# A change to a kernel

A Trainium2 kernel in raw Bass. Each change is traced through the code before it is run; then its result is given, and at the end why.

## The inputs

From the reference program:

~~~python
D_MODEL = 1024
BATCH = 1
SEQ = 256
DEPTH = 1
A_HEADS = 8
A_HEAD_DIM = 64
A_WIDTH = A_HEADS * A_HEAD_DIM
MOBA_BLOCK = 256
MOBA_TOPK = 3
MOBA_QCHUNK = 128
M_HEADS = 4
M_HEAD_DIM = 128
M_WIDTH = M_HEADS * M_HEAD_DIM
M_CONV = 4
M_CHUNK = 64
N_EXPERTS = 32
TOP_K = 4
D_FF = 1024
SWIGLU_LIMIT = 7.0
SWIGLU_ALPHA = 1.702
MOE_BLOCK = 256
ROPE_THETA = 10000.0
EPS = 1e-6
NEG = -1e30
IN_SIZES = (A_WIDTH, A_WIDTH, A_WIDTH, M_WIDTH, M_WIDTH, M_WIDTH, M_WIDTH, M_HEADS, M_HEADS, D_MODEL, D_MODEL)
IN_SPLITS = tuple(sum(IN_SIZES[:i + 1]) for i in range(len(IN_SIZES) - 1))
IN_COLS = sum(IN_SIZES)
kernel_name = 'hybrid_moba_mlstm_moe_block'
_drawn_inputs = setup_inputs
def setup_inputs(seed: int = 0) -> dict:
    key = jax.random.key(seed)
    ks = jax.random.split(key, 18)
    f32 = jnp.float32
    L = DEPTH
    def nrm(k, shape, scale):
        return jax.random.normal(k, shape, f32) * scale
    return {
        'x': nrm(ks[0], (BATCH, SEQ, D_MODEL), 1.0),
        'norm_mix_w': 1.0 + nrm(ks[1], (L, D_MODEL), 0.02),
        'w_in': nrm(ks[2], (L, D_MODEL, IN_COLS), D_MODEL ** -0.5),
        'm_conv_w': nrm(ks[3], (L, M_CONV, 2 * M_WIDTH), M_CONV ** -0.5),
        'm_conv_b': nrm(ks[4], (L, 2 * M_WIDTH), 0.01),
        'm_gate_bias': jnp.concatenate([nrm(ks[5], (L, M_HEADS), 0.1),
                                        3.0 + 3.0 * jax.random.uniform(ks[6], (L, M_HEADS), f32)], axis=-1),
        'm_head_norm_w': 1.0 + nrm(ks[7], (L, M_WIDTH), 0.02),
        'w_branch': nrm(ks[8], (L, A_WIDTH + M_WIDTH, D_MODEL), A_WIDTH ** -0.5),
        'w_out': nrm(ks[9], (L, D_MODEL, D_MODEL), D_MODEL ** -0.5),
        'norm_ffn_w': 1.0 + nrm(ks[10], (L, D_MODEL), 0.02),
        'w_router': nrm(ks[11], (L, D_MODEL, N_EXPERTS), D_MODEL ** -0.5),
        'b_router': nrm(ks[12], (L, N_EXPERTS), 0.01),
        'w_mlp1': nrm(ks[13], (L, N_EXPERTS, D_MODEL, 2 * D_FF), D_MODEL ** -0.5),
        'b_mlp1': nrm(ks[14], (L, N_EXPERTS, 2 * D_FF), 0.01),
        'w_mlp2': nrm(ks[15], (L, N_EXPERTS, D_FF, D_MODEL), D_FF ** -0.5),
        'b_mlp2': nrm(ks[16], (L, N_EXPERTS, D_MODEL), 0.01),
        'norm_final_w': 1.0 + nrm(ks[17], (D_MODEL,), 0.02),
    }
def setup_inputs(seed=0):
    import zlib
    import numpy as np
    out = dict(_drawn_inputs(seed))
    spreads = {}
    factors = {'m_conv_b': 3.531,
     'm_head_norm_w': 2.82,
     'b_mlp1': 8.0,
     'b_mlp2': 8.0,
     'norm_final_w': 2.869}
    for name, (base, spread) in spreads.items():
        noise = np.random.default_rng([zlib.crc32(name.encode()), seed]).standard_normal(out[name].shape)
        drawn = base * np.exp(spread * noise) if base else spread * noise
        out[name] = __import__('jax').numpy.asarray(drawn.astype(out[name].dtype))
    for name, factor in factors.items():
        out[name] = (out[name] * factor).astype(out[name].dtype)
    return out
~~~

## The kernel

This version passes the check below. Parts that the changes do not touch are left out, as marked.

~~~python
from contextlib import ExitStack
import numpy as np
import concourse.bass as bass
from concourse import mybir
F32 = mybir.dt.float32
I32 = mybir.dt.int32
ALU = mybir.AluOpType
ACT = mybir.ActivationFunctionType
AX = mybir.AxisListType.X
P = 128
S = 256
TT = S // P
D = 1024
KB = D // P
AH, ADH = 8, 64
MH, MDH = 4, 128
# ... lines 17 to 19 left out
E = 32
TOPK = 4
FF = 1024
C = 64
# ... lines 24 to 28 left out
N = 512
# ... lines 30 to 39 left out
ITEMS = E + S * TOPK // C
# ... lines 41 to 43 left out
K_MASK, K_MASKT, K_LOWER, K_ONES = 320, 448, 576, 704
K_IOTA, K_SEL, K_END = 832, 1088, 1600
# ... lines 46 to 64 left out
def build(nc, x, norm_mix_w, w_in, m_conv_w, m_conv_b, m_gate_bias, m_head_norm_w, w_branch, w_out,
          norm_ffn_w, w_router, b_router, w_mlp1, b_mlp1, w_mlp2, b_mlp2, norm_final_w, table, out):
    with ExitStack() as ctx:
        def sb(name, shape, dt=F32):
            return ctx.enter_context(nc.sbuf_tensor(name, shape, dt))
        def sem(name):
            return ctx.enter_context(nc.semaphore(name))
        ring = sb("ring", [P, RING, SLOT])
        cst = sb("cst", [P, K_END])
        xs = sb("xs", [P, TT, D])
        xn = sb("xn", [P, TT, D])
        xnT = sb("xnT", [P, KB, S])
        rows = sb("rows", [60, P])
        cols = sb("cols", [P, 60])
        gbias = sb("gbias", [MH, 2])
        wgate = sb("wgate", [P, KB, 2 * MH])
        wr = sb("wr", [P, KB, E])
        brt = sb("brt", [P, E])
# ... lines 83 to 88 stand in the diff
        vaug = sb("vaug", [P, TT, MH, MDH + 1])
        av = sb("av", [P, TT, AW])
        smo = sb("smo", [P, TT, MW])
        sga = sb("sga", [P, TT, D])
        sgm = sb("sgm", [P, TT, D])
        hm = sb("hm", [P, TT, MH, MDH])
        dn = sb("dn", [P, MH, 3, TT])
        hs = sb("hs", [P, 4, TT, MH])
        qk = sb("qk", [P, 2, TT, AW])
        rt = sb("rt", [P, 2, AW])
        am = sb("am", [P, AH, 4, TT])
        qkT = xn[:, :, :].rearrange("p a (b s) -> p (a b) s", s=S)
# ... lines 101 to 111 left out
        mgT = xnT
        lg = sb("lg", [P, TT, 6, E])
        mx8 = sb("mx8", [P, TT, 16])
        pos = sb("pos", [P, TT, E + 1])
        gate = sb("gate", [P, TT, E + 1])
        gateT = sb("gateT", [E, S])
        cnt = sb("cnt", [1, 5, E])
        first_item = sb("first_item", [1, E + 2], I32)
        item_expert = sb("item_expert", [1, ITEMS + 1], I32)
# ... lines 121 to 127 stand in the diff
        sig = moe2[:, 0:N]
        actT = moe2[:, N:2 * N].rearrange("p (j c) -> p j c", j=4)
        yw = moe2[:, 2 * N:3 * N]
        oneh = hm[:, :, 0, 0:C]
        gated = hm[:, :, 1, :]
        gatedT = smo[:, 0, 0:S]
        B = [ctx.enter_context(nc.psum_tensor(f"bank{i}", [P, N], F32)) for i in range(8)]
        s_wffn = sem("norm_ffn_w_in")
        s_x, s_cst, s_small, s_small2 = sem("x_in"), sem("constants_in"), sem("small_in"), sem("late_small_in")
        landed = [sem(f"slot{i}_landed") for i in range(RING)]
        slots_used = sem("slots_used")
        sumsq, meansq, root, rstd = sem("sumsq"), sem("meansq"), sem("root"), sem("rstd")
        xn_ready = sem("xn_ready")
        rows_turned, cols_ready = sem("rows_turned"), sem("cols_ready")
        xT_turned, xT_even, xT_odd = sem("xT_turned"), sem("xT_even"), sem("xT_odd")
        gates_done, grow, gexp = sem("gates_done"), sem("gate_rows"), sem("gate_exp")
        pads = sem("pads")
        taken = {n: sem(f"taken_{n}") for n in SLICES}
        conv, silu_sig, silu = sem("conv"), sem("silu_sigmoid"), sem("silu")
        mbc, gcols, gcols_act, diag, wexp = sem("m_broadcast"), sem("gate_cols"), sem("gate_cols_exp"), sem("diag"), sem("w_exp")
        mqk_done, wqk, mpv, mden, mh = sem("m_qk"), sem("w_times_qk"), sem("m_pv"), sem("m_den"), sem("m_h")
        hnorm, hroot, ym = sem("head_norm"), sem("head_root"), sem("y_m")
        rope = sem("rope")
        qkT_turned, qkT_ready = sem("qkT_turned"), sem("qkT_ready")
        scored, masked, smax, nsmax = sem("scored"), sem("masked"), sem("score_max"), sem("neg_max")
        probs, psum_r, pnorm = sem("probs"), sem("prob_recip"), sem("prob_normed")
        p_turned, pT_ready, apv, yaT_ready = sem("p_turned"), sem("pT_ready"), sem("a_pv"), sem("yaT_ready")
        ym_turned, ymT_ready = sem("ym_turned"), sem("ymT_ready")
        branched, gated_br, merged = sem("branched"), sem("gated_branch"), sem("merged")
        mg_turned, mgT_ready, mixed, resid = sem("merged_turned"), sem("mergedT_ready"), sem("mixed"), sem("resid")
        logits_done, router = sem("logits_done"), sem("router")
        rexp = sem("router_exp")
# ... lines 160 to 172 stand in the diff
        def wcol(i):
            return cols[:, i:i + 1]
        NORM_MIX, NORM_FFN, CONV_W, CONV_B, HEAD_W = 0, 8, 16, 48, 56
# ... lines 176 to 179 left out
        def wslice(n):
            return slab(2 * n, 2).rearrange("p a (k n) -> p (a k) n", n=N)
# ... lines 182 to 186 left out
        def _(sp):
            sp.dma_start(xs[:, :, :], x[0].rearrange("(t p) d -> p t d", p=P)).then_inc(s_x, 16)
            sp.dma_start(cst[:, :], table[:, :]).then_inc(s_cst, 16)
            sp.wait_ge(s_small, 16 * 8)
            for n, name in enumerate(SLICES):
                if 2 * n >= RING:
                    sp.wait_ge(slots_used, 2 * n + 2 - RING)
                src = w_in2[:, COL[name]:COL[name] + N].rearrange("(k p) n -> p k n", p=P)
# ... lines 195 to 213 left out
            sp.wait_ge(tabled, 1)
# ... lines 215 to 219 left out
        def _(pool):
# ... lines 221 to 224 left out
            pool.wait_ge(tabled, 1)
            with pool.Fori(1, E) as e:
                before = pool.value_load(first_item[0:1, bass.ds(e, 1)], min_val=1, max_val=ITEMS - 1)
                pool.wait_ge(b1_free, before)
                pool.dma_start(b1row, b_mlp1[0, bass.ds(e, 1), :]).then_inc(b1_in, 16)
        @block.scalar
        def _(act):
# ... lines 232 to 236 left out
            for g in range(2):
                act.dma_start(gbias[:, g:g + 1], m_gate_bias[0, g * MH:(g + 1) * MH].rearrange("(h a) -> h a", a=1))\
                   .then_inc(s_small, 16)
            act.dma_start(wgate[:, :, :], w_in2[:, O_MI:O_MI + 2 * MH].rearrange("(k p) n -> p k n", p=P))\
# ... lines 241 to 246 stand in the diff
            def take(name, outs, func=ACT.Copy):
                n = SLICES.index(name)
                act.wait_ge(slots_used, 2 * n + 2)
                for j in range(2):
                    src = B[2 * (n % 2) + j][:, :]
                    dst = outs(j)
# ... lines 253 to 258 stand in the diff
                act.wait_ge(xT_turned, k // 2 + 1)
                nc.scalar.activation(xnT[:, k, :], B[4 + k // 2][:, (k % 2) * S:(k % 2 + 1) * S], ACT.Copy,
                                     scale=wcol(NORM_MIX + k)).then_inc(xT_odd, 1)
            act.wait_ge(grow, 3)
            nc.scalar.activation(gr[:, 3, :], gr[:, 2, :], ACT.Exp, scale=-1.0).then_inc(gexp, 1)
            act.wait_ge(grow, 4)
            nc.scalar.activation(gr[:, 3, :], gr[:, 3, :], ACT.Ln).then_inc(gexp, 1)
# ... lines 266 to 274 left out
            nc.scalar.activation(gcol[:, 1, :, :], B[6][:, 8:16].rearrange("p (t h) -> p t h", t=TT), ACT.Exp)\
              .then_inc(gcols_act, 1)
            act.wait_ge(diag, 1)
            for h in range(MH):
                off = B[4 + h // 2][:, (h % 2) * S + P:(h % 2) * S + 2 * P]
                for b, (src, s0) in enumerate(((dg[:, 2 * h, :], 0), (off, 0), (dg[:, 2 * h + 1, :], 1))):
                    nc.scalar.activation(wm[:, h, b, :], src, ACT.Exp, bias=gcol[:, 0, s0, h:h + 1]).then_inc(wexp, 1)
# ... lines 282 to 284 left out
            nc.scalar.activation(hs[:, 2, :, :], hs[:, 1, :, :], ACT.Sqrt).then_inc(hroot, 1)
            def softmax(h):
# ... lines 287 to 289 left out
                for t in range(TT):
                    lo, hi = (0, P) if t == 0 else (P, 3 * P)
                    nc.scalar.activation(ps[:, h % 4, lo:hi], B[4 + h % 4][:, lo:hi], ACT.Exp,
                                         bias=am[:, h, 1, t:t + 1], scale=ADH ** -0.5,
                                         accum_out=am[:, h, 2, t:t + 1]).then_inc(probs, 1)
            for h in range(4):
                softmax(h)
            take("ga0", lambda j: sga[:, j, 0:N], ACT.Sigmoid)
            take("ga1", lambda j: sga[:, j, N:D], ACT.Sigmoid)
            act.wait_ge(rope, 2 * TT)
            act.dma_start(b2, b_mlp2[0]).then_inc(s_small2, 16)
            for h in range(4, AH):
                softmax(h)
            take("gm0", lambda j: sgm[:, j, 0:N], ACT.Sigmoid)
            take("gm1", lambda j: sgm[:, j, N:D], ACT.Sigmoid)
            act.wait_ge(ym, 3)
            act.dma_start(wffn, norm_ffn_w[0:1, :].broadcast_to([P, D])).then_inc(s_wffn, 16)
            act.wait_ge(apv, 4)
            act.dma_start(wfin, norm_final_w.rearrange("(a d) -> a d", a=1).broadcast_to([P, D]))\
               .then_inc(s_small2, 16)
            for t in range(TT):
                for b in range(2):
                    act.wait_ge(mg_turned, 2 * t + b + 1)
# ... lines 313 to 330 stand in the diff
                act.wait_ge(glu_ready, i + 1)
                nc.scalar.activation(sig, glu, ACT.Sigmoid, scale=ALPHA).then_inc(sig_ready, 1)
                take_xg(i + 2)
                act.wait_ge(turned_b, i + 1)
                nc.scalar.activation(actT[:, 2:4, :], B[4][:, 0:2 * P].rearrange("p (j c) -> p j c", j=2), ACT.Copy)\
# ... lines 336 to 341 stand in the diff
                act.dma_start(out[0, t * P:(t + 1) * P, :], xn[:, t, :]).then_inc(out_sem, 16)
        @block.tensor
        def _(pe):
            mm = nc.tensor.matmul
            def turn(i):
                pe.wait_ge(xn_ready, TT * (i + 1))
                for k in range(KB):
                    for t in range(TT):
                        last = nc.tensor.transpose(B[4 + k // 2][:, (k % 2) * S + t * P:(k % 2) * S + (t + 1) * P],
                                                   xn[:, t, k * P:(k + 1) * P], ident)
                    if k % 2:
                        last.then_inc(xT_turned, 1)
            def project(n):
# ... lines 355 to 363 stand in the diff
                    if n < 2:
                        for f in range(2):
                            for k in range(KB):
                                last = mm(bank[:, f * S:(f + 1) * S], w[:, k, (2 * j + f) * P:(2 * j + f + 1) * P],
                                          xnT[:, k, :], start=(k == 0), stop=(k == KB - 1))
                    else:
                        for k in range(KB):
                            last = mm(bank[:, :], xnT[:, k, j * P:(j + 1) * P], w[:, k, :],
                                      start=(k == 0), stop=(k == KB - 1))
                last.then_inc(slots_used, 2)
            pe.wait_ge(s_cst, 16)
            pe.wait_ge(s_small, 16 * 8)
            nc.tensor.transpose(B[0][:, 0:60], rows[:, :], ident[0:60, 0:60]).then_inc(rows_turned, 1)
            turn(0)
# ... lines 378 to 389 stand in the diff
                mm(B[4 + h // 2][:, (h % 2) * S:(h % 2 + 1) * S], cst[0:MH, K_SEL + P * h:K_SEL + P * (h + 1)],
                   gr[:, 6, :], start=True, stop=True).then_inc(mbc, 1)
            for g, row in enumerate((5, 7)):
                for t in range(TT):
                    last = nc.tensor.transpose(B[6][:, 8 * g + MH * t:8 * g + MH * (t + 1)],
                                               gr[:, row, t * P:(t + 1) * P], ident[0:MH, 0:MH])
            last.then_inc(mbc, 1)
            project(2)
            project(3)
            pe.wait_ge(silu, 2 * MH)
            for h in range(MH):
# ... lines 401 to 403 left out
                mm(B[4 + h][:, 0:S], mqk[:, MH + h, 0:P], mqk[:, h, :], start=True, stop=True)
                mm(B[4 + h][:, S:S + P], mqk[:, MH + h, P:S], mqk[:, h, P:S], start=True, stop=True)\
                    .then_inc(mqk_done, 1)
            project(4)
            pe.wait_ge(taken["mv"], 2)
            for h in range(MH):
# ... lines 410 to 413 left out
                mm(o[:, S:S + MDH + 1], wm[:, h, 2, :], vaug[:, 1, h, :], start=False, stop=True).then_inc(mpv, 1)
# ... lines 415 to 424 left out
            def scores(h):
# ... lines 426 to 431 left out
                mm(o[:, P:3 * P], q[:, P:S], k[:, :], start=True, stop=True).then_inc(scored, 1)
# ... lines 433 to 498 left out
            for t in range(TT):
                for k in range(KB):
                    if k % 4 == 0:
                        pe.wait_ge(merged, 2 * t + k // 4 + 1)
                    last = nc.tensor.transpose(B[4 + 2 * t + k // 4][:, (k % 4) * P:(k % 4 + 1) * P],
                                               mg[:, t, k * P:(k + 1) * P], ident)
# ... lines 505 to 509 left out
            for c in range(2 * TT):
                t, n = c // 2, c % 2
                pe.wait_ge(mgT_ready, 2 * (t + 1))
                for k in range(KB):
                    last = mm(B[c][:, :], mgT[:, k, t * P:(t + 1) * P], wblock(Q_OUT, k)[:, n * N:(n + 1) * N],
                              start=(k == 0), stop=(k == KB - 1))
# ... lines 516 to 520 left out
            pe.wait_ge(s_small2, 16 * 4)
            pe.wait_ge(xT_even, 6)
            pe.wait_ge(xT_odd, 6)
            for t in range(TT):
                for k in range(KB):
# ... lines 526 to 532 stand in the diff
            mm(B[5][0:1, 0:E], ones[:, 0:1], sel[1], start=False, stop=True).then_inc(counted, 1)
# ... lines 534 to 578 stand in the diff
                        last = mm(B[4 + u][g * C:(g + 1) * C, :], ones[0:1, 0:C],
# ... lines 580 to 597 stand in the diff
                                               actv[:, j * P:(j + 1) * P], ident)
                    if j == 1:
                        last.then_inc(turned_a, 1)
                last.then_inc(turned_b, 1)
                for j in range(4):
# ... lines 603 to 609 stand in the diff
                    for h in range(2):
                        for g in range(2):
                            last = mm(B[7][g * C:(g + 1) * C, :], actT[:, j, h * C:(h + 1) * C],
# ... lines 613 to 634 stand in the diff
            dve.wait_ge(rows_turned, 1)
            v.tensor_copy(cols[:, :], B[0][:, 0:60]).then_inc(cols_ready, 1)
            dve.wait_ge(cols_ready, 1)
            for k in (0, 1, 4, 5):
                dve.wait_ge(xT_turned, k // 2 + 1)
                v.tensor_scalar(xnT[:, k, :], B[4 + k // 2][:, (k % 2) * S:(k % 2 + 1) * S], wcol(NORM_MIX + k),
# ... lines 641 to 647 stand in the diff
            dve.wait_ge(gexp, 1)
            v.tensor_scalar(gr[:, 3, :], gr[:, 3, :], 1.0, None, ALU.add).then_inc(grow, 1)
            dve.wait_ge(gexp, 2)
            v.scalar_tensor_tensor(out=gr[:, 4, :], in0=gr[:, 1, :], scalar=0.0, in1=gr[:, 3, :],
                                   op0=ALU.min, op1=ALU.subtract).then_inc(grow, 1)
            dve.wait_ge(grow, 5)
            v.tensor_tensor_scan(gr[:, 2, :], gr[:, 4, :], gr[:, 4, :], 0.0, ALU.add, ALU.bypass).then_inc(grow, 1)
            dve.wait_ge(grow, 6)
            v.tensor_tensor(gr[:, 5, :], gr[:, 0, :], gr[:, 2, :], ALU.subtract).then_inc(grow, 1)
            dve.wait_ge(grow, 7)
            v.tensor_tensor_scan(gr[:, 4, :], gr[:, 5, :], gr[:, 5, :], 0.0, ALU.max, ALU.bypass).then_inc(grow, 1)
            dve.wait_ge(grow, 8)
            v.tensor_scalar(gr[:, 6, :], gr[:, 4, :], -1.0, None, ALU.mult).then_inc(grow, 1)
            v.scalar_tensor_tensor(out=gr[:, 7, :], in0=gr[:, 2, :], scalar=-1.0, in1=gr[:, 4, :],
                                   op0=ALU.mult, op1=ALU.subtract).then_inc(grow, 1)
            def convolve(g):
                dve.wait_ge(taken["mk" if g else "mq"], 2)
                for j in range(CONV - 1, -1, -1):
                    for b in range(MH * g, MH * (g + 1)):
# ... lines 667 to 670 left out
                        else:
                            dve.wait_ge(conv, MH * CONV * g + MH * (CONV - 2 - j) + (b - MH * g) + 1)
                            v.scalar_tensor_tensor(out=mqk[:, b, :], in0=pre[:, b, j:j + S], scalar=w,
                                                   in1=mqk[:, b, :], op0=ALU.mult, op1=ALU.add).then_inc(conv, 1)
            def silu_mul(g):
                dve.wait_ge(silu_sig, g + 1)
                for b in range(MH * g, MH * (g + 1)):
                    v.scalar_tensor_tensor(out=mqk[:, b, :], in0=mqk[:, b, :], scalar=MDH ** -0.5 if g else 1.0,
                                           in1=sg[:, b, :], op0=ALU.mult, op1=ALU.mult).then_inc(silu, 1)
            def rotate(g):
# ... lines 681 to 683 left out
                for t in range(TT):
# ... lines 685 to 690 left out
                    v.tensor_tensor(a, src, cos, ALU.mult).then_inc(rope_step, 1)
                    v.tensor_tensor(b[:, :, 32:64], src[:, :, 0:32], sin, ALU.mult).then_inc(rope_step, 1)
                    v.tensor_tensor(b[:, :, 0:32], src[:, :, 32:64], sin, ALU.mult).then_inc(taken[name], 1)
# ... lines 694 to 696 left out
                    v.tensor_tensor(o[:, :, 32:64], a[:, :, 32:64], b[:, :, 32:64], ALU.add).then_inc(rope_step, 1)
                    dve.wait_ge(rope_step, 4 * (TT * g + t) + 4)
                    dve.sem_inc(rope, 1)
# ... lines 700 to 713 left out
            dve.sem_inc(diag, 1)
            rotate(0)
            for h in range(MH):
# ... lines 717 to 719 left out
                v.tensor_tensor(w, B[4 + h][:, 0:3 * P], w, ALU.mult).then_inc(wqk, 1)
            rotate(1)
            dve.wait_ge(gcols_act, 1)
            for h in range(MH):
# ... lines 724 to 726 left out
                v.tensor_scalar(dn[:, h, 2, :], den, -1.0, None, ALU.mult).then_inc(mden, 1)
# ... lines 728 to 732 left out
                v.reciprocal(dn[:, h, 1, :], dn[:, h, 0, :]).then_inc(mden, 1)
# ... lines 734 to 741 left out
            v.tensor_tensor(hsq, hall, hall, ALU.mult).then_inc(hnorm, 1)
            dve.wait_ge(hnorm, 1)
            v.tensor_reduce(hs[:, 0, :, :].rearrange("p t h -> p (t h)"), hsq.rearrange("p (a d) -> p a d", a=8),
                            AX, ALU.add).then_inc(hnorm, 1)
            dve.wait_ge(hnorm, 2)
            v.tensor_scalar(hs[:, 1, :, :], hs[:, 0, :, :], 1.0 / MDH, EPS, ALU.mult, ALU.add).then_inc(hnorm, 1)
# ... lines 748 to 752 left out
            v.reciprocal(hs[:, 3, :, :], hs[:, 2, :, :]).then_inc(ym, 1)
            dve.wait_ge(ym, 1)
            v.tensor_tensor(h8, h8, hs[:, 3, :, :].rearrange("p t h -> p (t h)").unsqueeze(2).broadcast_to([P, 8, MDH]),
                            ALU.mult).then_inc(ym, 1)
            dve.wait_ge(ym, 2)
            dve.wait_ge(taken["mo"], 2)
            v.tensor_tensor(hall, hall, smo[:, :, :].rearrange("p t n -> p (t n)"), ALU.mult).then_inc(ym, 1)
            mask = cst[:, K_MASK:K_MASK + P]
            def head_max(h):
                dve.wait_ge(scored, h + 1)
                o = B[4 + h % 4]
                for t in range(TT):
                    d = o[:, 2 * P * t:2 * P * t + P]
                    v.tensor_tensor(d, d, mask, ALU.add).then_inc(masked, 1)
                dve.wait_ge(masked, 2 * h + 2)
                for t in range(TT):
                    lo, hi = (0, P) if t == 0 else (P, 3 * P)
                    v.tensor_reduce(am[:, h, 0, t:t + 1], o[:, lo:hi], AX, ALU.max).then_inc(smax, 1)
                dve.wait_ge(smax, 2 * h + 2)
                v.tensor_scalar(am[:, h, 1, :], am[:, h, 0, :], -ADH ** -0.5, None, ALU.mult).then_inc(nsmax, 1)
            def head_norm(h):
                dve.wait_ge(probs, 2 * h + 2)
                v.reciprocal(am[:, h, 3, :], am[:, h, 2, :]).then_inc(psum_r, 1)
# ... lines 776 to 797 left out
            for b in range(MH):
                dve.wait_ge(ym_turned, b // 2 + 1)
                v.tensor_scalar(ymT[:, b, :], B[4 + b // 2 * 2 + 1][:, (b % 2) * S:(b % 2 + 1) * S], wcol(HEAD_W + b),
                                None, ALU.mult).then_inc(ymT_ready, 1)
            dve.wait_ge(taken["gm1"], 2)
            for c in range(2 * TT):
# ... lines 804 to 808 left out
                cut = slice(n * N, (n + 1) * N)
                v.tensor_tensor(sga[:, t, cut], B[2 - 2 * (c % 2)][:, :], sga[:, t, cut], ALU.mult).then_inc(gated_br, 1)
                v.tensor_tensor(sgm[:, t, cut], B[2 - 2 * (c % 2) + 1][:, :], sgm[:, t, cut], ALU.mult).then_inc(gated_br, 1)
                dve.wait_ge(gated_br, 2 * c + 2)
                v.tensor_tensor(mg[:, t, cut], sga[:, t, cut], sgm[:, t, cut], ALU.add).then_inc(merged, 1)
            for c in range(2 * TT):
                t, n = c // 2, c % 2
                cut = slice(n * N, (n + 1) * N)
                if c < 2 * TT - 1:
                    dve.wait_ge(mixed, c + 1)
# ... lines 819 to 827 stand in the diff
                v.scalar_tensor_tensor(out=xn[:, t, :], in0=xs[:, t, :], scalar=st[:, 6 + t:7 + t], in1=wffn,
                                       op0=ALU.mult, op1=ALU.mult).then_inc(xn_ready, 1)
            for b in (0, 2):
                dve.wait_ge(xT_turned, 4 + b + 1)
# ... lines 832 to 884 stand in the diff
                v.scalar_tensor_tensor(out=pos[:, t, 0:E], in0=B[6][:, t * E:(t + 1) * E], scalar=1.0,
                                       in1=lg[:, t, 1, :], op0=ALU.add, op1=ALU.mult).then_inc(pos_step, 1)
            dve.wait_ge(pos_step, 2)
            v.tensor_scalar(pos[:, :, 0:E], pos[:, :, 0:E], -1.0, None, ALU.add).then_inc(pos_ready, 1)
            v.memset(pos[:, :, E:E + 1], -1.0).then_inc(pos_ready, 1)
            v.memset(gate[:, :, E:E + 1], 0.0).then_inc(pos_ready, 1)
            dve.wait_ge(gate_turned, 1)
            v.tensor_copy(gateT[:, :], B[7][0:E, 0:S]).then_inc(gateT_ready, 1)
            dve.wait_ge(pos_ready, 3)
            dve.wait_ge(gateT_ready, 1)
            dve.sem_inc(pos_ready, 1)
# ... lines 896 to 919 stand in the diff
                v.tensor_scalar(glu, B[4][:, :], LIMIT, None, ALU.min).then_inc(glu_ready, 1)
                v.tensor_scalar(lin, B[5][:, :], LIMIT, -LIMIT, ALU.min, ALU.max).then_inc(lin_ready, 1)
                dve.wait_ge(glu_ready, i + 1)
                dve.wait_ge(lin_ready, i + 1)
                v.scalar_tensor_tensor(out=lin, in0=lin, scalar=1.0, in1=glu, op0=ALU.add, op1=ALU.mult)\
                 .then_inc(glin, 1)
                dve.wait_ge(glin, i + 1)
                dve.wait_ge(sig_ready, i + 1)
# ... lines 928 to 941 stand in the diff
                                       op0=ALU.mult, op1=ALU.mult).then_inc(normed, 1)
_INS = ["x", "norm_mix_w", "w_in", "m_conv_w", "m_conv_b", "m_gate_bias", "m_head_norm_w", "w_branch", "w_out",
# ... lines 944 to 960 left out
~~~

## The check

Each version is built for the chip and then run in the instruction-level simulator with its race detector on. The run must end, and the outputs must be finite and agree with the reference within bounds. A version can fail by a data race, a semaphore race, a deadlock, NaN or inf, wrong values, a read of memory that it has not written, or a refusal by the build. The simulator fills memory that was never written with NaN and refuses most reads of bytes that still belong to an earlier tile. The race detector takes semaphore waits and drains, with what follows from them, as order. Queue order serves between TensorE's matmuls and transposes, except in the row-tile case below; on another engine it does not order a compute instruction's write after an earlier compute instruction's read, whatever the distance. It also counts as data races, when nothing orders them, two engines on one PSUM bank and 32-partition quadrant, reads included; two matmuls from different row tiles of one tiling mode into one bank and quadrant; and two Pool instructions in which different Q7 cores both read or both write the same 16 partitions, the cores being counted from each operand's start partition. A wait on an engine's compute instruction covers its earlier compute instructions. Most reads of SBUF or PSUM bytes last written under another tensor's name are refused, padding included.

## Change 1, to the kernel above

~~~diff
--- before.py
+++ after.py
@@ -83,6 +83,7 @@
         st = sb("st", [P, 16])
         pre = sb("pre", [P, 2 * MH, S + 3])
         mqk = sb("mqk", [P, 2 * MH, S])
+        warm = sb("warm", [1, 1])
         gr = sb("gr", [MH, 8, S])
         gcol = sb("gcol", [P, 2, TT, MH])
         wm = sb("wm", [P, MH, 3, P])
@@ -121,7 +122,8 @@
         item_sum = sb("item_sum", [1, ITEMS + 1])
         moe = sga[:, :, :].rearrange("p t n -> p (t n)")
         moe2 = sgm[:, :, :].rearrange("p t n -> p (t n)")
-        xgT = moe[:, 0:N].rearrange("p (k s) -> p k s", k=KB)
+        xgT = moe[:, 0:N].rearrange("p (j g s) -> p j g s", j=4, g=2)
+        xg = moe2[:, 3 * N:4 * N]
         glu = moe[:, N:2 * N]
         lin = moe[:, 2 * N:3 * N]
         actv = moe[:, 3 * N:4 * N]
@@ -160,13 +162,16 @@
         ranked, pos_ready, counted, tabled = sem("ranked"), sem("pos_ready"), sem("counted"), sem("tabled")
         gate_turned, gateT_ready = sem("gate_turned"), sem("gateT_ready")
         b1_in, b1_free = sem("b1_in"), sem("b1_free")
-        onehot, gath, xg_ready = sem("onehot"), sem("gathered"), sem("xg_ready")
+        onehot, gath, xg_out, xg_turned, xg_ready = (sem("onehot"), sem("gathered"), sem("xg_out"), sem("xg_turned"),
+                                                      sem("xg_ready"))
         gated_ready, gt_turned, gT_ready = sem("gated_ready"), sem("gates_turned"), sem("gatedT_ready")
         glu_ready, lin_ready, sig_ready, act_ready = sem("glu_ready"), sem("lin_ready"), sem("sigmoid_ready"), sem("act_ready")
         turned_a, turned_b, actT_a, actT_b = sem("act_turned_a"), sem("act_turned_b"), sem("actT_a_ready"), sem("actT_b_ready")
         yw_ready, scat, normed = sem("y_ready"), sem("scattered"), sem("normed")
         rope_step, diag_half, router_step = sem("rope_step"), sem("diag_half"), sem("router_step")
         count_step, pos_step, glin = sem("count_step"), sem("pos_step"), sem("glu_times_lin")
+        last_rows = sem("last_rows")
+        warmed, neg_top, chosen, gates_ready = sem("warmed"), sem("neg_top"), sem("chosen"), sem("gates_ready")
         out_sem = sem("out_stored")
         ident = cst[:, K_ID:K_ID + P]
         ones = cst[:, K_ONES:K_ONES + P]
@@ -241,6 +246,14 @@
                .then_inc(s_small, 16)
             act.dma_start(wr[:, :, :], w_router[0].rearrange("(k p) n -> p k n", p=P)).then_inc(s_small2, 16)
             act.dma_start(brt[:, :], b_router[0:1, :].broadcast_to([P, E])).then_inc(s_small2, 16)
+            def preload(func):
+                nc.scalar.activation(warm[:, :], cst[0:1, K_ONES:K_ONES + 1], func).then_inc(warmed, 1)
+            def squares(i):
+                for t in range(TT):
+                    if i:
+                        act.wait_ge(resid, 2 * TT * (i - 1) + 2 * (t + 1))
+                    nc.scalar.activation(xn[:, t, :], xs[:, t, :], ACT.Square, accum_out=st[:, t:t + 1])\
+                      .then_inc(sumsq, 1)
             def norm_root(i):
                 act.wait_ge(meansq, i + 1)
                 nc.scalar.activation(st[:, 4:6], st[:, 2:4], ACT.Sqrt).then_inc(root, 1)
@@ -253,6 +266,8 @@
                     if len(dst.shape) == 3:
                         src = src.rearrange("p (a b) -> p a b", a=dst.shape[1])
                     nc.scalar.activation(dst, src, func).then_inc(taken[name], 1)
+            act.wait_ge(s_x, 16)
+            squares(0)
             norm_root(0)
             act.wait_ge(cols_ready, 1)
             for k in (2, 3, 6, 7):
@@ -313,18 +328,20 @@
                     src = B[4 + 2 * t + b][:, :].rearrange("p (k s) -> p k s", k=4)
                     nc.scalar.activation(mgT[:, 4 * b:4 * b + 4, t * P:(t + 1) * P], src, ACT.Copy)\
                       .then_inc(mgT_ready, 1)
+            preload(ACT.Sqrt)
+            squares(1)
             norm_root(1)
             for b in (1, 3):
                 act.wait_ge(xT_turned, 4 + b + 1)
                 nc.scalar.activation(xnT[:, 2 * b:2 * b + 2, :], B[4 + b][:, :].rearrange("p (k s) -> p k s", k=2),
                                      ACT.Copy).then_inc(xT_odd, 1)
-            act.wait_ge(router, 4)
+            preload(ACT.Exp)
+            act.wait_ge(neg_top, 1)
             for t in range(TT):
                 nc.scalar.activation(lg[:, t, 2, :], lg[:, t, 0, :], ACT.Exp, bias=mx8[:, t, 8:9]).then_inc(rexp, 1)
             def take_xg(ready):
                 act.wait_ge(gath, ready)
-                nc.scalar.activation(xgT, B[6][:, :].rearrange("p (k s) -> p k s", k=KB), ACT.Copy)\
-                  .then_inc(xg_ready, 1)
+                nc.scalar.activation(xg, B[6][:, :], ACT.Copy).then_inc(xg_out, 1)
             take_xg(1)
             items = act.value_load(first_item[0:1, E:E + 1], min_val=1, max_val=ITEMS - 1)
             with act.Fori(0, items) as i:
@@ -336,6 +353,8 @@
                   .then_inc(actT_b, 1)
                 act.wait_ge(slots_used, i * PER_EXPERT + (Q_MOE + PER_EXPERT))
                 nc.scalar.activation(yw, B[7][:, :], ACT.Copy).then_inc(yw_ready, 1)
+            preload(ACT.Sqrt)
+            squares(2)
             norm_root(2)
             for t in range(TT):
                 act.wait_ge(normed, t + 1)
@@ -355,9 +374,7 @@
                 name = SLICES[n]
                 w = wslice(n)
                 pe.wait_ge(landed[slot_of(2 * n)], 16 * (loads_before(2 * n) + 1))
-                if n < 2:
-                    pe.wait_ge(grow, 2)
-                else:
+                if n >= 2:
                     pe.wait_ge(taken[SLICES[n - 2]], 2)
                 for j in range(2):
                     bank = B[2 * (n % 2) + j]
@@ -378,12 +395,12 @@
             pe.wait_ge(cols_ready, 1)
             pe.wait_ge(xT_even, 4)
             pe.wait_ge(xT_odd, 4)
+            project(0)
             for g in range(2):
                 for k in range(KB):
-                    last = mm(B[g][0:MH, 0:S], wgate[:, k, g * MH:(g + 1) * MH], xnT[:, k, :],
+                    last = mm(B[4 + g][0:MH, 0:S], wgate[:, k, g * MH:(g + 1) * MH], xnT[:, k, :],
                               start=(k == 0), stop=(k == KB - 1))
                 last.then_inc(gates_done, 1)
-            project(0)
             project(1)
             pe.wait_ge(grow, 10)
             for h in range(MH):
@@ -526,7 +543,7 @@
                     last = mm(B[4][:, t * E:(t + 1) * E], xnT[:, k, t * P:(t + 1) * P], wr[:, k, :],
                               start=(k == 0), stop=(k == KB - 1))
             last.then_inc(logits_done, 1)
-            pe.wait_ge(router, 8)
+            pe.wait_ge(chosen, 1)
             sel = [lg[:, t, 1, :] for t in range(TT)]
             lower = cst[:, K_LOWER:K_LOWER + P]
             mm(B[5][0:1, 0:E], ones[:, 0:1], sel[0], start=True, stop=False)
@@ -534,45 +551,45 @@
             mm(B[6][:, 0:E], lower, sel[0], start=True, stop=True)
             mm(B[6][:, E:2 * E], lower, sel[1], start=True, stop=False)
             mm(B[6][:, E:2 * E], ones, sel[0], start=False, stop=True).then_inc(ranked, 1)
-            pe.wait_ge(router, 14)
+            pe.wait_ge(gates_ready, 1)
             for t in range(TT):
                 last = nc.tensor.transpose(B[7][0:E, t * P:(t + 1) * P], gate[:, t, 0:E], ident)
             last.then_inc(gate_turned, 1)
+            pe.wait_ge(tabled, 1)
+            pe.wait_ge(pos_ready, 4)
+            def gather(ready):
+                pe.wait_ge(onehot, ready)
+                for t in range(TT):
+                    for g in range(2):
+                        last = mm(B[6][g * C:(g + 1) * C, :], oneh[:, t, :], xn[:, t, g * N:(g + 1) * N],
+                                  start=(t == 0), stop=(t == TT - 1), skip_group_check=True)
+                last.then_inc(gath, 1)
+            def turn_rows(ready):
+                pe.wait_ge(xg_out, ready)
+                for j in range(4):
+                    last = nc.tensor.transpose(B[6][:, j * P:(j + 1) * P], xg[:, j * P:(j + 1) * P], ident)
+                last.then_inc(xg_turned, 1)
+            def scatter():
+                for t in range(TT):
+                    for g in range(2):
+                        for c in range(2):
+                            o = c * C
+                            last = mm(B[2 * t + g][o:o + C, :], gatedT[g * C:(g + 1) * C, t * P + o:t * P + o + C],
+                                      yw[g * C:(g + 1) * C, :], start=False, stop=False, skip_group_check=True)
+                last.then_inc(scat, 1)
+            gather(2)
+            pe.wait_ge(s_small2, 16 * 4)
             pe.wait_ge(gateT_ready, 1)
-            pe.wait_ge(resid, 2 * TT)
             for t in range(TT):
                 for g in range(2):
                     mm(B[2 * t + g][:, :], gateT[:, t * P:(t + 1) * P], b2[:, g * N:(g + 1) * N],
                        start=True, stop=False, skip_group_check=True)
-            pe.wait_ge(tabled, 1)
-            pe.wait_ge(pos_ready, 4)
-            def gather(bank_free, ready):
-                pe.wait_ge(gT_ready, bank_free)
-                pe.wait_ge(onehot, ready)
-                for k in range(KB):
-                    for t in range(TT):
-                        last = mm(B[6][:, k * C:(k + 1) * C], xn[:, t, k * P:(k + 1) * P], oneh[:, t, :],
-                                  start=(t == 0), stop=(t == TT - 1))
-                last.then_inc(gath, 1)
-            def turn_gates(bank_free, ready):
-                pe.wait_ge(xg_ready, bank_free)
-                pe.wait_ge(gated_ready, ready)
-                for t in range(TT):
-                    last = nc.tensor.transpose(B[6][:, t * P:(t + 1) * P], gated[:, t, :], ident)
-                last.then_inc(gt_turned, 1)
-            def scatter(ready):
-                pe.wait_ge(yw_ready, ready)
-                pe.wait_ge(gT_ready, ready)
-                for t in range(TT):
-                    for g in range(2):
-                        last = mm(B[2 * t + g][:, :], gatedT[g * C:(g + 1) * C, t * P:(t + 1) * P],
-                                  yw[g * C:(g + 1) * C, :], start=False, stop=False, skip_group_check=True)
-                last.then_inc(scat, 1)
-            gather(1, 2)
-            turn_gates(1, 2)
+            turn_rows(1)
+            pe.sem_inc(gt_turned, 1)
             items = pe.value_load(first_item[0:1, E:E + 1], min_val=1, max_val=ITEMS - 1)
             with pe.Fori(0, items) as i:
                 e = pe.value_load(item_expert[0:1, bass.ds(i, 1)], min_val=0, max_val=E - 1)
+                pe.wait_ge(gT_ready, i + 1)
                 pe.wait_ge(b1_in, 16 * e + 16)
                 for u in range(2):
                     for g in range(2):
@@ -580,18 +597,20 @@
                                   b1row[0:1, u * FF + g * N:u * FF + (g + 1) * N], start=True, stop=False,
                                   skip_group_check=True)
                 last.then_inc(b1_free, 1)
-                scatter(i + 1)
                 pe.wait_ge(xg_ready, i + 1)
                 for k in range(KB):
                     q = slot_of(Q_MOE + k)
+                    if k == 1:
+                        pe.wait_ge(yw_ready, i + 1)
                     pe.wait_ge(landed[q], e * 16 + 16 * (loads_before(Q_MOE + k) + 1))
                     for u in range(2):
                         for g in range(2):
-                            last = mm(B[4 + u][g * C:(g + 1) * C, :], xgT[:, k, :],
+                            last = mm(B[4 + u][g * C:(g + 1) * C, :], xgT[:, k % 4, k // 4, :],
                                       ring[:, q, u * FF + g * N:u * FF + (g + 1) * N],
                                       start=False, stop=(k == KB - 1), skip_group_check=True)
                     last.then_inc(slots_used, 1)
-                gather(i + 2, 2 * i + 4)
+                scatter()
+                gather(2 * i + 4)
                 pe.wait_ge(act_ready, i + 1)
                 for j in range(4):
                     last = nc.tensor.transpose(B[7 if j < 2 else 4][:, (j % 2) * P:(j % 2 + 1) * P],
@@ -603,7 +622,11 @@
                     if j == 0:
                         pe.wait_ge(actT_a, i + 1)
                     if j == 2:
-                        turn_gates(i + 2, 2 * i + 4)
+                        turn_rows(i + 2)
+                        pe.wait_ge(gated_ready, 2 * i + 2)
+                        for t in range(TT):
+                            last = nc.tensor.transpose(B[5][:, t * P:(t + 1) * P], gated[:, t, :], ident)
+                        last.then_inc(gt_turned, 1)
                         pe.wait_ge(actT_b, i + 1)
                     q = slot_of(Q_MOE + KB + j)
                     pe.wait_ge(landed[q], e * 16 + 16 * (loads_before(Q_MOE + KB + j) + 1))
@@ -613,22 +636,21 @@
                                       ring[:, q, h * D + g * N:h * D + (g + 1) * N],
                                       start=(j == 0 and h == 0), stop=(j == 3 and h == 1), skip_group_check=True)
                     last.then_inc(slots_used, 1)
-            scatter(items + 1)
+            pe.wait_ge(gT_ready, items + 1)
+            pe.wait_ge(yw_ready, items + 1)
+            pe.sem_inc(last_rows, 1)
+            pe.wait_ge(last_rows, 1)
+            scatter()
         @block.vector
         def _(dve):
             v = nc.vector
-            def norm(i, t_from=0):
+            def norm(i):
                 dve.wait_ge(sumsq, TT * (i + 1))
                 v.tensor_scalar(st[:, 2:4], st[:, 0:2], 1.0 / D, EPS, ALU.mult, ALU.add).then_inc(meansq, 1)
                 dve.wait_ge(root, i + 1)
                 v.reciprocal(st[:, 6:8], st[:, 4:6]).then_inc(rstd, 1)
                 dve.wait_ge(rstd, i + 1)
-            def squares(t):
-                v.tensor_tensor_reduce(xn[:, t, :], xs[:, t, :], xs[:, t, :], 1.0, 0.0, ALU.mult, ALU.add,
-                                       st[:, t:t + 1]).then_inc(sumsq, 1)
             dve.wait_ge(s_x, 16)
-            for t in range(TT):
-                squares(t)
             norm(0)
             for t in range(TT):
                 v.tensor_scalar(xn[:, t, :], xs[:, t, :], st[:, 6 + t:7 + t], None, ALU.mult).then_inc(xn_ready, 1)
@@ -641,7 +663,7 @@
                                 None, ALU.mult).then_inc(xT_even, 1)
             dve.wait_ge(gates_done, 2)
             for g in range(2):
-                v.tensor_scalar(gr[:, g, :], B[g][0:MH, 0:S], gbias[:, g:g + 1], None, ALU.add).then_inc(grow, 1)
+                v.tensor_scalar(gr[:, g, :], B[4 + g][0:MH, 0:S], gbias[:, g:g + 1], None, ALU.add).then_inc(grow, 1)
             dve.wait_ge(grow, 2)
             v.scalar_tensor_tensor(out=gr[:, 2, :], in0=gr[:, 1, :], scalar=-1.0, in1=gr[:, 1, :],
                                    op0=ALU.mult, op1=ALU.max).then_inc(grow, 1)
@@ -819,9 +841,6 @@
                 else:
                     dve.wait_ge(slots_used, Q_MOE)
                 v.tensor_tensor(xs[:, t, cut], B[c][:, :], xs[:, t, cut], ALU.add).then_inc(resid, 1)
-                if n:
-                    dve.wait_ge(resid, c + 1)
-                    squares(t)
             norm(1)
             dve.wait_ge(s_wffn, 16)
             for t in range(TT):
@@ -832,53 +851,51 @@
                 v.tensor_copy(xnT[:, 2 * b:2 * b + 2, :], B[4 + b][:, :].rearrange("p (k s) -> p k s", k=2))\
                  .then_inc(xT_even, 1)
             dve.wait_ge(s_small2, 16 * 4)
-            for t in range(TT):
-                dve.wait_ge(logits_done, 1)
-                v.tensor_tensor(lg[:, t, 0, :], B[4][:, t * E:(t + 1) * E], brt[:, :], ALU.add).then_inc(router_step, 1)
-                dve.wait_ge(router_step, 3 * t + 1)
+            dve.wait_ge(logits_done, 1)
+            v.tensor_tensor(lg[:, :, 0, :], B[4][:, 0:TT * E].rearrange("p (t e) -> p t e", t=TT),
+                            brt[:, :].unsqueeze(1).broadcast_to([P, TT, E]), ALU.add).then_inc(router_step, 1)
+            dve.wait_ge(router_step, 1)
+            for t in range(TT):
                 v.max(out=mx8[:, t, 0:8], in_=lg[:, t, 0, :]).then_inc(router_step, 1)
-                dve.wait_ge(router_step, 3 * t + 2)
-                v.tensor_scalar(mx8[:, t, 8:9], mx8[:, t, 0:1], -1.0, None, ALU.mult).then_inc(router, 1)
-                v.tensor_scalar(mx8[:, t, TOPK:8], mx8[:, t, TOPK:8], 0.0, 3.0e38, ALU.mult, ALU.add)\
-                 .then_inc(router_step, 1)
-                dve.wait_ge(router_step, 3 * t + 3)
+            dve.wait_ge(router_step, 3)
+            v.memset(mx8[:, :, TOPK:8], 3.0e38).then_inc(router_step, 1)
+            v.tensor_scalar(mx8[:, :, 8:9], mx8[:, :, 0:1], -1.0, None, ALU.mult).then_inc(neg_top, 1)
+            dve.wait_ge(router_step, 4)
+            for t in range(TT):
                 v.match_replace(out=lg[:, t, 3, :], in_to_replace=mx8[:, t, 0:8], in_values=lg[:, t, 0, :],
-                                imm_value=-3.0e38).then_inc(router, 1)
-            dve.wait_ge(router, 4)
-            for t in range(TT):
-                v.tensor_tensor(lg[:, t, 1, :], lg[:, t, 0, :], lg[:, t, 3, :], ALU.not_equal).then_inc(router, 1)
-            dve.wait_ge(router, 6)
+                                imm_value=-3.0e38).then_inc(router_step, 1)
+            dve.wait_ge(router_step, 6)
+            v.tensor_tensor(lg[:, :, 1, :], lg[:, :, 0, :], lg[:, :, 3, :], ALU.not_equal).then_inc(chosen, 1)
+            dve.wait_ge(chosen, 1)
             dve.wait_ge(rexp, 2)
-            for t in range(TT):
-                v.tensor_tensor_reduce(lg[:, t, 4, :], lg[:, t, 2, :], lg[:, t, 1, :], 1.0, 0.0, ALU.mult, ALU.add,
-                                       mx8[:, t, 9:10]).then_inc(router, 1)
-            dve.wait_ge(router, 8)
-            for t in range(TT):
-                v.reciprocal(mx8[:, t, 10:11], mx8[:, t, 9:10]).then_inc(router, 1)
-            dve.wait_ge(router, 10)
-            for t in range(TT):
-                v.tensor_scalar(gate[:, t, 0:E], lg[:, t, 4, :], mx8[:, t, 10:11], None, ALU.mult).then_inc(router, 1)
+            v.tensor_tensor(lg[:, :, 4, :], lg[:, :, 2, :], lg[:, :, 1, :], ALU.mult).then_inc(router, 1)
+            dve.wait_ge(router, 1)
+            v.tensor_reduce(mx8[:, :, 9:10].rearrange("p t a -> p (t a)"), lg[:, :, 4, :], AX, ALU.add).then_inc(router, 1)
+            dve.wait_ge(router, 2)
+            v.reciprocal(mx8[:, :, 10:11], mx8[:, :, 9:10]).then_inc(router, 1)
+            dve.wait_ge(router, 3)
+            v.tensor_tensor(gate[:, :, 0:E], lg[:, :, 4, :], mx8[:, :, 10:11].broadcast_to([P, TT, E]), ALU.mult)\
+             .then_inc(gates_ready, 1)
             dve.wait_ge(counted, 1)
-            v.tensor_scalar(cnt[:, 0, :], B[5][0:1, 0:E], C + 0.5, 1.0, ALU.is_gt, ALU.add).then_inc(router, 1)
-            v.tensor_scalar(cnt[:, 1, :], B[5][0:1, 0:E], 2 * C + 0.5, None, ALU.is_gt).then_inc(router, 1)
-            dve.wait_ge(router, 14)
+            v.tensor_scalar(cnt[:, 0, :], B[5][0:1, 0:E], C + 0.5, 1.0, ALU.is_gt, ALU.add).then_inc(count_step, 1)
+            v.tensor_scalar(cnt[:, 1, :], B[5][0:1, 0:E], 2 * C + 0.5, None, ALU.is_gt).then_inc(count_step, 1)
             v.tensor_scalar(cnt[:, 2, :], B[5][0:1, 0:E], 3 * C + 0.5, None, ALU.is_gt).then_inc(count_step, 1)
             v.tensor_tensor(cnt[:, 0, :], cnt[:, 0, :], cnt[:, 1, :], ALU.add).then_inc(count_step, 1)
-            dve.wait_ge(count_step, 2)
+            dve.wait_ge(count_step, 4)
             v.tensor_tensor(cnt[:, 0, :], cnt[:, 0, :], cnt[:, 2, :], ALU.add).then_inc(count_step, 1)
-            dve.wait_ge(count_step, 3)
+            dve.wait_ge(count_step, 5)
             v.tensor_tensor_scan(cnt[:, 3, :], cnt[:, 0, :], cnt[:, 0, :], 0.0, ALU.add, ALU.bypass).then_inc(count_step, 1)
             v.memset(first_item[:, 0:1], 0).then_inc(count_step, 1)
-            dve.wait_ge(count_step, 5)
+            dve.wait_ge(count_step, 7)
             v.tensor_copy(first_item[:, 1:E + 1], cnt[:, 3, :]).then_inc(count_step, 1)
             v.tensor_scalar(first_item[:, E + 1:E + 2], cnt[:, 3, E - 1:E], 1.0, None, ALU.add).then_inc(count_step, 1)
             spread = moe2[0:1, 0:ITEMS * E].rearrange("p (i e) -> p i e", e=E)
             v.tensor_tensor(spread, cnt[:, 3, :].unsqueeze(1).broadcast_to([1, ITEMS, E]),
                             cst[0:1, K_IOTA:K_IOTA + ITEMS].unsqueeze(2).broadcast_to([1, ITEMS, E]), ALU.is_le)\
              .then_inc(count_step, 1)
-            dve.wait_ge(count_step, 8)
+            dve.wait_ge(count_step, 10)
             v.tensor_reduce(item_sum[:, 0:ITEMS], spread, AX, ALU.add).then_inc(count_step, 1)
-            dve.wait_ge(count_step, 9)
+            dve.wait_ge(count_step, 11)
             v.tensor_copy(item_expert[:, 0:ITEMS], item_sum[:, 0:ITEMS]).then_inc(tabled, 1)
             dve.wait_ge(ranked, 1)
             for t in range(TT):
@@ -896,24 +913,29 @@
             dve.wait_ge(tabled, 1)
             v.memset(gatedT, 0.0).then_inc(gT_ready, 1)
             v.memset(yw, 0.0).then_inc(yw_ready, 1)
-            def one_hots(e, i):
+            def place(e, i):
                 after = dve.value_load(first_item[0:1, bass.ds(e + 1, 1)], min_val=1, max_val=ITEMS)
                 r = nc.s_assert_within(after - 1 - i, 0, NR - 1, skip_runtime_bounds_check_because=
                                        "an expert has 1 to NR tiles, by the sum that made the table")
-                places = cst[:, bass.ds(r * C + K_IOTA, C)]
-                for t in range(TT):
-                    v.tensor_scalar(oneh[:, t, :], places, pos[:, t, bass.ds(e, 1)], None, ALU.is_equal)\
-                     .then_inc(onehot, 1)
-                for t in range(TT):
-                    v.tensor_scalar(gated[:, t, :].rearrange("p (g s) -> p g s", g=2),
-                                    places.unsqueeze(1).broadcast_to([P, 2, C]), pos[:, t, bass.ds(e, 1)],
-                                    gate[:, t, bass.ds(e, 1)], ALU.is_equal, ALU.mult).then_inc(gated_ready, 1)
+                return cst[:, bass.ds(r * C + K_IOTA, C)], [pos[:, t, bass.ds(e, 1)] for t in range(TT)]
+            def one_hots(e, i):
+                places, at = place(e, i)
+                for t in range(TT):
+                    v.tensor_scalar(oneh[:, t, :], places, at[t], None, ALU.is_equal).then_inc(onehot, 1)
+            def take_xgT(ready):
+                dve.wait_ge(xg_turned, ready)
+                v.tensor_copy(xgT, B[6][:, :].rearrange("p (j g s) -> p j g s", j=4, g=2)).then_inc(xg_ready, 1)
             one_hots(dve.value_load(item_expert[0:1, 0:1], min_val=0, max_val=E), 0)
+            take_xgT(1)
             items = dve.value_load(first_item[0:1, E:E + 1], min_val=1, max_val=ITEMS - 1)
             with dve.Fori(0, items) as i:
+                e = dve.value_load(item_expert[0:1, bass.ds(i, 1)], min_val=0, max_val=E)
+                places, at = place(e, i)
                 dve.wait_ge(gt_turned, i + 1)
-                dve.wait_ge(scat, i + 1)
-                v.tensor_copy(gatedT, B[6][:, 0:S]).then_inc(gT_ready, 1)
+                for t in range(TT):
+                    v.tensor_scalar(gated[:, t, :].rearrange("p (g s) -> p g s", g=2),
+                                    places.unsqueeze(1).broadcast_to([P, 2, C]), at[t],
+                                    gate[:, t, bass.ds(e, 1)], ALU.is_equal, ALU.mult).then_inc(gated_ready, 1)
                 dve.wait_ge(gath, i + 1)
                 one_hots(dve.value_load(item_expert[0:1, bass.ds(i + 1, 1)], min_val=0, max_val=E), i + 1)
                 dve.wait_ge(slots_used, i * PER_EXPERT + (Q_MOE + KB))
@@ -928,14 +950,14 @@
                 v.tensor_tensor(actv, lin, sig, ALU.mult).then_inc(act_ready, 1)
                 dve.wait_ge(turned_a, i + 1)
                 v.tensor_copy(actT[:, 0:2, :], B[7][:, 0:2 * P].rearrange("p (j c) -> p j c", j=2)).then_inc(actT_a, 1)
+                take_xgT(i + 2)
+                dve.wait_ge(gt_turned, i + 2)
+                v.tensor_copy(gatedT, B[5][:, 0:S]).then_inc(gT_ready, 1)
             dve.wait_ge(scat, items + 1)
             for c in range(2 * TT):
                 t, n = c // 2, c % 2
                 cut = slice(n * N, (n + 1) * N)
                 v.tensor_tensor(xs[:, t, cut], B[c][:, :], xs[:, t, cut], ALU.add).then_inc(resid, 1)
-                if n:
-                    dve.wait_ge(resid, 2 * TT + c + 1)
-                    squares(t)
             norm(2)
             for t in range(TT):
                 v.scalar_tensor_tensor(out=xn[:, t, :], in0=xs[:, t, :], scalar=st[:, 6 + t:7 + t], in1=wfin,
~~~

### Trace

1. The diff, in order.
- New tensor `warm` [1,1].
- `xgT` becomes a `p j g s` view of `moe[:, 0:N]`; new `xg = moe2[:, 3*N:4*N]`.
- New semaphores `xg_out`, `xg_turned`, `last_rows`, `warmed`, `neg_top`, `chosen`, `gates_ready`.
- ScalarE gets `preload` and `squares`, writing `warm`, `xn` and `st`; `take_xg` fills `xg` instead of `xgT`.
- TensorE: gate projections go to B[4], B[5], after `project(0)`; the `grow` wait goes.
- TensorE waits on `chosen` and `gates_ready`; `gather`, `turn_rows`, `scatter` and the loop are reordered over B[0] to B[7].
- VectorE: `squares` goes; the gate read moves to B[4+g].
- VectorE: the router is merged over t, and the `cnt` lines count on `count_step` instead of `router`.
- VectorE: `gated` is built in the loop, with `take_xgT` and the B[5] copy.

2. `warm`: is it raced by its three writes? The first is followed by `squares(1)`. `norm_root(1)` then waits `meansq` 2, which VectorE raises after `sumsq` 4, so that write is finished before `preload(ACT.Exp)`. The loop's chain through `resid` and earlier waits covers the third. The source `cst` is reached through `cols_ready`, behind `rows_turned`, behind the TensorE wait on `s_cst`. Clean.

3. `squares` on ScalarE: trip i=1 waits `resid` 2 and 4; trip i=2 waits 6 and 8. VectorE adds 4 to `resid` per residual pass, so the counts meet. `sumsq` reaches 2, 4 and 6, as `TT*(i+1)` asks. In the last pass the `xn` write follows `resid` 6, which VectorE raises after `scat`, and TensorE issues that scatter after its last gather read `xn`. Closed.

4. Gates in B[4], B[5]: those banks held the turned x. TensorE passes `xT_even` 4 and `xT_odd` 4 first. `project(0)` overwrites B[0] after `cols_ready`, so the column copy is out. B[4] is rewritten by the `mbc` matmuls only after `grow` 10, past VectorE's reads at `grow` 1 and 2. The dropped wait is covered.

5. `xg` layout: gather puts x[s, g*512+n] at partition 64g+s, column n. The transpose of block j gives column j*128+64g+s for feature (4g+j)*128+p. The view `[p, j, g, s]` read at `k % 4, k // 4` is feature block k. For k=5: j=1, g=1, block 5. `spread` takes `ITEMS*E` = 48*32 = 1536 = 3N columns, so it does not touch `xg` at 3N. Values agree.

6. Gather in B[6]: g=0 takes quadrants 0 and 1, g=1 takes 2 and 3, so the two start flags clear separate regions, as the Trainium skill's PSUM page states. `scatter`: g picks the row tile (0 or 64) and bank 2t+g, so different row tiles of the 64-row mode never share a bank. Closed.

7. Loop counts. `gt_turned` is 1 from `pe.sem_inc`, and VectorE writes `gated` at i=0 on 1; the transposes need `gated_ready` 2, then raise 2, which the end of the VectorE trip awaits (i+2). `gT_ready` is 1 by the memset, i+2 after trip i; TensorE waits i+1 before its bias rows enter B[5]. `xg_out`, `xg_turned`, `xg_ready` each run one ahead. Middle trip i=5: gather waits `onehot` 14; VectorE has made 2+2*6 = 14 after `gath` 6. Last trip: the tail waits `gT_ready` and `yw_ready` at items+1, both reached. No cycle: TensorE's gather precedes its `act_ready` wait, and VectorE's one-hots precede its `slots_used` wait.

8. Banks: B[6] is read by ScalarE before `xg_out`, rewritten by `turn_rows` after it, read by VectorE, and rewritten by the next gather after `xg_ready` i+1. B[7] is rewritten after `yw_ready` i+1 of the previous trip. B[5] is read by VectorE for `gatedT` after `gt_turned`. Clean.

9. Router: `router_step` is 1 (logits), 3 (two `max`), 4 (memset), 6 (two `match_replace`); each consumer waits that value. `chosen`, `router` 1, 2, 3 and `gates_ready` follow likewise. `mx8[:, :, 9:10].rearrange("p t a -> p (t a)")` merges a stride of 16 with a size-1 dim; whether the builder takes it is not shown, and nothing printed says it refuses.

10. The `cnt` lines. Old: `cnt[:, 0, :]` and `cnt[:, 1, :]` counted on `router` to 14, then `dve.wait_ge(router, 14)`, then `cnt[:, 2, :]` and the add. New: three `tensor_scalar` raise `count_step` to 1, 2 and 3, and directly after comes `v.tensor_tensor(cnt[:, 0, :], cnt[:, 0, :], cnt[:, 1, :], ALU.add)`. The first wait, `dve.wait_ge(count_step, 4)`, stands after that add. Does anything order the add after the writes of `cnt` 0 and 1? The last VectorE wait before them is `counted` 1, which concerns TensorE. The removed wait was the only one, and no drain is printed.

11. Does the queue serve? The add reads `cnt` 1 with one instruction between, `cnt` 0 with two, and rewrites `cnt` 0. The Trainium skill's VectorE page says that the pipeline flush does not make a same-engine read-after-write safe and that a semaphore is the order; it also measures that one intervening op removes the stale read on silicon. The stated check counts waits and drains as order, with queue order granted to TensorE. On the chip the values would probably be right, but the pair is unordered for the detector. The later steps (`count_step` 5, 7, 10, 11) are all waited: 5 after the third add, 7 after scan and memset, 10 after three more, 11 after the reduce.

12. Weighing: the loop's rotation, the banks and the layouts close. The one open place is the add at `count_step` 4, on every schedule, since its two operands are written by the same engine with no wait between. It is met in the routing table, before the loop. Some doubt remains over whether the detector accepts the gap of one instruction. The forecast is a data race on `cnt`.

Verdict before the run: it fails with a data race (chance of passing: 23 in 100).

### Result

The version failed with a data race.

~~~text
RaceCondition: Single-core race (core 0)
READ(cnt) without proper synchronization with prior op WRITE(cnt) which is DVE instruction #235, but this READ is only synchronized with DVE instructions through #233.
Prior Instruction I-1651 : DVE TensorScalarPtr wait:S[counted]>=1 out=[dt.float32@cnt_set:[[160, 1], [1, 32]]] in=[dt.float32@bank5_set:[[512, 1], [1, 32]], 64.5, 1] op0=AluOpType.is_gt reverse0=False op1=AluOpType.add reverse1=False apply_transpose=False is_tensor_scalar_addr=False is_scalar_tensor_tensor=False is_tensor_tensor_scan=False negate_second_output=False  update:S[count_step]++1
Current Instruction I-1654 : DVE TensorTensor out=[dt.float32@cnt_set:[[160, 1], [1, 32]]] in=[dt.float32@cnt_set:[[160, 1], [1, 32]], dt.float32@cnt_set+32:[[160, 1], [1, 32]]] op=AluOpType.add  update:S[count_step]++1
~~~

## Trying a fix

Step 10 names this fault: I-1654 is the add that reads `cnt`, I-1651 the `64.5` compare that wrote it, DVE instruction #235, while waits reach only #233. A repair by a wait must wait for `count_step` 2 before the add; placing it before the third compare restores the removed wait's position.

~~~diff
--- before.py
+++ after.py
@@ -880,4 +880,5 @@
             v.tensor_scalar(cnt[:, 0, :], B[5][0:1, 0:E], C + 0.5, 1.0, ALU.is_gt, ALU.add).then_inc(count_step, 1)
             v.tensor_scalar(cnt[:, 1, :], B[5][0:1, 0:E], 2 * C + 0.5, None, ALU.is_gt).then_inc(count_step, 1)
+            dve.wait_ge(count_step, 2)
             v.tensor_scalar(cnt[:, 2, :], B[5][0:1, 0:E], 3 * C + 0.5, None, ALU.is_gt).then_inc(count_step, 1)
             v.tensor_tensor(cnt[:, 0, :], cnt[:, 0, :], cnt[:, 1, :], ALU.add).then_inc(count_step, 1)
~~~

The wait counts both compares that write the add's operands, and the third increment comes only after it. The later waits at 4, 5, 7, 10 and 11 keep their counts, because the patch adds no increment. It cannot block: both increments stand directly before it in the same stream. The other printed handoffs of `cnt`, the router and the loop banks appear ordered. The remaining risk is a second fault that the early stop hid in the rotated loop. Chance of passing: 86 in 100.

The patched version passed the check.

The pass confirms the cause: with `dve.wait_ge(count_step, 2)` both writes come before the add, and no second fault shows. It is a cure that keeps the move to `count_step`; the third compare is held back too, as in the kernel before the change. The cause says that a repair "must wait for `count_step` 2"; that is the least count, and 3 directly before the add also covers both writes. The patched version was not run on a chip.

## Why change 1 failed

The deciding rule is the check's: only waits and drains order VectorE instructions, not their queue. Before the change `dve.wait_ge(router, 14)` protected the add, since the writes of `cnt[:, 0, :]` and `cnt[:, 1, :]` raised `router` to 13 and 14.

On a chip the harm is doubtful: the Trainium skill's VectorE page asks for order, yet measured that one intervening instruction removes the stale read. This code on a chip: not run.

The trace in hindsight. Step 10 decided it. Two side remarks are false.

Step 2, "The loop's chain through `resid` and earlier waits covers the third": the `resid` waits stand in `squares(2)`, after the third `preload`. The order comes earlier, from `rexp` 2 on VectorE through the one-hots to ScalarE's `gath` wait.

Step 11, "5 after the third add": `count_step` 5 follows the second add; the first add gives 4.

The result settles step 12's doubt: the detector does not accept intervening instructions as order. Step 9's doubt over the `mx8` rearrange is settled as well, since the failing and the patched version were both built.

To carry over. When a change moves increments to another semaphore and deletes the old wait, list every operand that the deleted wait ordered and find the wait or drain that now orders it before its next read or write, on the same VectorE queue too.
